# A change to a kernel

A Trainium2 kernel in raw Bass. Each change is traced through the code before it is run; then its result is given, and at the end why.

## The inputs

From the reference program:

~~~python
D_MODEL = 2048
BATCH = 1
SEQ = 256
DEPTH = 1
MLA_HEADS = 8
MLA_Q_RANK = 512
MLA_KV_RANK = 256
MLA_NOPE = 128
MLA_ROPE = 64
MLA_V = 128
ROPE_THETA = 10000.0
Q_BLOCK = 128
GLA_HEADS = 4
GLA_DK = D_MODEL // 2 // GLA_HEADS
GLA_DV = D_MODEL // GLA_HEADS
GLA_GATE_RANK = 16
GLA_TAU = 16.0
GLA_CHUNK = 64
D_FF = 5632
CONV_WIDTH = 3
EPS = 1e-6
IN_SIZES = (MLA_Q_RANK, MLA_KV_RANK, MLA_ROPE,
            GLA_HEADS * GLA_DK, GLA_HEADS * GLA_DK, GLA_HEADS * GLA_DV,
            GLA_GATE_RANK, GLA_HEADS * GLA_DV,
            D_MODEL, D_MODEL)
IN_OFFSETS = tuple(int(v) for v in np.cumsum(IN_SIZES)[:-1])
D_IN = int(sum(IN_SIZES))
kernel_name = 'hybrid_mla_gla_convffn_block'
_drawn_inputs = setup_inputs
def setup_inputs(seed: int = 0) -> dict:
    key = jax.random.key(seed)
    ks = jax.random.split(key, 24)
    def dense(k, shape):
        return jax.random.normal(k, (DEPTH,) + shape, jnp.float32) * (shape[0] ** -0.5)
    def gain(k, n):
        return 1.0 + 0.02 * jax.random.normal(k, (DEPTH, n), jnp.float32)
    def bias(k, n):
        return 0.01 * jax.random.normal(k, (DEPTH, n), jnp.float32)
    return {
        'x': jax.random.normal(ks[0], (BATCH, SEQ, D_MODEL), jnp.float32),
        'c': jax.random.normal(ks[1], (BATCH, D_MODEL), jnp.float32),
        'positions': jnp.broadcast_to(jnp.arange(SEQ, dtype=jnp.int32), (BATCH, SEQ)),
        'w_ada': dense(ks[2], (D_MODEL, 6 * D_MODEL)),
        'b_ada': bias(ks[3], 6 * D_MODEL),
        'g_pre_mix': gain(ks[4], D_MODEL),
        'w_in': dense(ks[5], (D_MODEL, D_IN)),
        'g_q_lat': gain(ks[6], MLA_Q_RANK),
        'w_q_up': dense(ks[7], (MLA_Q_RANK, MLA_HEADS * (MLA_NOPE + MLA_ROPE))),
        'g_kv_lat': gain(ks[8], MLA_KV_RANK),
        'w_kv_up': dense(ks[9], (MLA_KV_RANK, MLA_HEADS * (MLA_NOPE + MLA_V))),
        'w_gla_gate_up': dense(ks[10], (GLA_GATE_RANK, GLA_HEADS * GLA_DK)),
        'b_gla_gate': bias(ks[11], GLA_HEADS * GLA_DK),
        'g_gla_out': gain(ks[12], GLA_DV),
        'w_branch_a': dense(ks[13], (MLA_HEADS * MLA_V, D_MODEL)),
        'w_branch_b': dense(ks[14], (GLA_HEADS * GLA_DV, D_MODEL)),
        'w_mix_out': dense(ks[15], (D_MODEL, D_MODEL)),
        'g_post_mix': gain(ks[16], D_MODEL),
        'g_pre_ffn': gain(ks[17], D_MODEL),
        'w_ffn_up': dense(ks[18], (D_MODEL, 2 * D_FF)),
        'conv_w': jax.random.normal(ks[19], (DEPTH, CONV_WIDTH, 2 * D_FF), jnp.float32) * (CONV_WIDTH ** -0.5),
        'conv_b': bias(ks[20], 2 * D_FF),
        'w_ffn_down': dense(ks[21], (D_FF, D_MODEL)),
        'g_post_ffn': gain(ks[22], D_MODEL),
    }
def setup_inputs(seed=0):
    import zlib
    import numpy as np
    out = dict(_drawn_inputs(seed))
    spreads = {}
    factors = {'g_q_lat': 8.0,
     'g_kv_lat': 8.0,
     'b_gla_gate': 8.0,
     'g_gla_out': 27.17,
     'g_post_mix': 5.118,
     'g_pre_ffn': 13.495,
     'conv_b': 31.135,
     'g_post_ffn': 22.482}
    for name, (base, spread) in spreads.items():
        noise = np.random.default_rng([zlib.crc32(name.encode()), seed]).standard_normal(out[name].shape)
        drawn = base * np.exp(spread * noise) if base else spread * noise
        out[name] = __import__('jax').numpy.asarray(drawn.astype(out[name].dtype))
    for name, factor in factors.items():
        out[name] = (out[name] * factor).astype(out[name].dtype)
    return out
~~~

## The kernel

This version passes the check below. Parts that the changes do not touch are left out, as marked.

~~~python
from contextlib import ExitStack
import numpy as np
import concourse.bass as bass
from concourse import mybir
P = 128
F32 = mybir.dt.float32
F32R = mybir.dt.float32r
I32 = mybir.dt.int32
U8 = mybir.dt.uint8
ALU = mybir.AluOpType
ACT = mybir.ActivationFunctionType
AX = mybir.AxisListType.X
D = 2048
S = 256
NT = S // P
H = 8
NOPE, ROPE, VD = 128, 64, 128
QR, KVR = 512, 256
GH = 4
DK, DV = D // 2 // GH, D // GH
GR = 16
TAU = 16.0
FF = 5632
KT = D // P
EPS = 1e-6
THETA = 10000.0
C_Q = 0
C_KV = C_Q + QR
C_KR = C_KV + KVR
C_GQ = C_KR + ROPE
C_GK = C_GQ + GH * DK
C_GV = C_GK + GH * DK
C_LR = C_GV + GH * DV
C_OG = C_LR + GR
C_GA = C_OG + GH * DV
C_GB = C_GA + D
UC = 512
AC = 1024
RING = 4
ADA_BLOCK = D // P * (D // AC)
MLA_SCALE = float(NOPE + ROPE) ** -0.5
GLA_SCALE = float(DK) ** -0.5
LEVELS = 9
V_BADA, V_C, V_GPRE = 0, 96, 112
V_GQ, V_GKV, V_BGLA, V_GOUT, V_GFFN, V_CB = 128, 132, 134, 142, 146, 162
V_CW = 256
V_END = V_CW + 3 * 2 * FF // P
GROUPS = ([("misc", 8, 2), ("qlat", 8, 2)] + [("gq", 8, 2)] * 2
# ... lines 49 to 52 left out
def starts(name):
    u = t = p = 0
    a = 2 * ADA_BLOCK
    for kind, nu, nt in GROUPS:
        if kind == name:
            return u, t, p, a
        u, t, p = u + nu, t + nt, p + nu // 2 - 1
        if nu in (4, 8) and a < 6 * ADA_BLOCK:
            a += nu // 2
    return u, t, p, a
UNITS = starts("end")[0]
FIRST_OF = {g[0]: starts(g[0]) for g in GROUPS}
HALVES = {"mix": 0, "down": 8}
BANKS = 4
def level_masks():
    j, i = np.arange(P)[:, None], np.arange(P)[None, :]
    out = [i == j]
    for lv in range(1, LEVELS - 1):
        h = 1 << (lv - 1)
        out.append((i // (2 * h) == j // (2 * h)) & (j % (2 * h) < h) & (i % (2 * h) >= h))
    return np.concatenate(out, axis=1).astype(np.int32)
def constants():
    ident = np.eye(P, dtype=np.float32)
    rot = np.zeros((P, P), np.float32)
    for b in (0, ROPE):
        for m in range(ROPE // 2):
            rot[b + m + ROPE // 2, b + m] = -1.0
            rot[b + m, b + m + ROPE // 2] = 1.0
    q, k = np.arange(P)[:, None], np.arange(P)[None, :]
    causal = np.where(k <= q, 0.0, -1e30).astype(np.float32)
    inv = 1.0 / (np.float32(THETA) ** (np.arange(0, ROPE, 2, dtype=np.float32) / np.float32(ROPE)))
    inv = np.tile(inv.astype(np.float32), 4)[:, None]
    return np.ascontiguousarray(np.concatenate([ident, rot, causal, inv], axis=1))
def build(nc, ap, out):
# ... lines 87 to 90 left out
    with ctx:
        def sb(name, shape, dt):
            return ctx.enter_context(nc.sbuf_tensor(name, shape, dt))
        def sem(name):
            return ctx.enter_context(nc.semaphore(name))
# ... lines 96 to 113 left out
        def at(kb, name, shape, dt, size_kb):
            words = 1
            for n in shape[1:]:
                words *= n
            assert words * 4 <= size_kb * 1024 and (kb + size_kb) * 1024 <= cap_kb, name
            with nc.sbuf_tensor(name + "_before", [P, max(kb, 0) * 256 + 8], F32):
                with nc.sbuf_tensor(name, shape, dt) as t:
                    pass
            return t
# ... lines 123 to 126 left out
        B = 16
        cap_kb = (B + 137) * 1024
        ht = at(B + 0, "ht", [P, KT, 2, S], F32R, 32)
        ot = at(B + 32, "ot", [P, H, 2, S], F32R, 16)
# ... lines 131 to 148 left out
        lat_s = at(B + 54, "lat_s", [P, 6, 2, S], F32R, 12)
# ... lines 150 to 192 left out
        ps = ctx.enter_context(nc.psum_tensor("ps", [P, 8, UC], F32))
# ... lines 194 to 231 left out
        gate_row, gg_ready = sem("gate_row"), sem("gg_ready")
# ... lines 233 to 235 left out
        conv_first, gelu_done, hid_ready, hid_hi, hid_lo = (
            sem("conv_first"), sem("gelu_done"), sem("hid_ready"), sem("hid_hi"), sem("hid_lo"))
        sum_f, rms_f, out_ready = sem("sum_f"), sem("rms_f"), sem("out_ready")
        def halves(t, h):
            v = t[:, :, :].rearrange("p d (b s h) -> p (d b) s h", s=2, h=h)
            return v[:, :, 0, :], v[:, :, 1, :]
        def spread(col, like):
            return col.to_broadcast(list(like.shape))
        class Steps:
            def __init__(self, eng, s):
                self.eng, self.s, self.n = eng, s, 0
            def mark(self, ins):
                ins.then_inc(self.s, 1)
                self.n = self.n + 1
            def wait(self):
                self.eng.wait_ge(self.s, self.n)
        block = ctx.enter_context(nc.Block())
        @block.sync
        def _(sp):
            def load_unit(u, r, src):
                if not isinstance(u, int) or u >= RING:
                    sp.wait_ge(lo_done, u - (RING - 1))
                sp.dma_start(raw[:, r], src).then_inc(raw_loaded[r], 16)
            def load_ada(a, r, src):
                if not isinstance(a, int) or a >= RING:
                    sp.wait_ge(ada_used, a - (RING - 1))
                sp.dma_start(ada[:, r], src).then_inc(ada_loaded[r], 16)
            def two_kt(w, row0, col0):
                return w[bass.ds(row0, 2 * P), bass.ds(col0, UC)].rearrange("(k p) n -> p k n", p=P)
            def ada_src(block_no, kt, half):
                return w_ada[bass.ds(kt * P, P), bass.ds(block_no * D + half * AC, AC)]
            def group(u0, nu, src, a0=None, a_block=None, a_kt=None, slot0=0):
                for j in range(nu):
                    load_unit(u0 + j, (slot0 + j) % RING, src(j))
                    if a0 is not None and j % 2 == 1:
                        n = j // 2
                        load_ada(a0 + n, n % RING, ada_src(a_block, a_kt + n // 2, n % 2))
            def small(dst, src, loaded=rows_loaded):
                sp.dma_start(dst, src).then_inc(loaded, 16)
            def as_rows(v):
                return v.rearrange("(r c) -> r c", c=P)
            def first_ada(half, i):
                for r in range(RING):
                    a = 2 * KT * half + 4 * i + r
                    load_ada(a, r, ada_src(r % 2, 2 * i + r // 2, half))
            def load_misc(j):
                r = j % RING
                rs = w_in[j * 2 * P:(j + 1) * 2 * P, :].rearrange("(k p) n -> p k n", p=P)
                if j >= RING:
                    sp.wait_ge(lo_done, j - (RING - 1))
                sp.dma_start(raw[:, r, :, 0:320], rs[:, :, C_KV:C_KV + 320]).then_inc(raw_loaded[r], 16)
                sp.dma_start(raw[:, r, :, 320:384], rs[:, :, C_KR:C_KR + ROPE]).then_inc(raw_loaded[r], 16)
                sp.dma_start(raw[:, r, :, 384:512], rs[:, :, C_LR:C_LR + P]).then_inc(raw_loaded[r], 16)
# ... lines 289 to 364 left out
            with sp.Fori(0, 2) as g:
                for n in range(2):
                    group(u0 + 8 * g + 4 * n, 4, lambda j: two_kt(w_branch_a, 256 * j, 2 * UC * g + UC * n),
                          None, None, None, s0)
                    for m in range(2):
                        load_ada(a0 + 4 * g + 2 * n + m, 2 * n + m, ada_src(2, 12 + 2 * g + n, m))
# ... lines 371 to 375 left out
            with sp.Fori(0, 4) as g:
                group(u0 + 8 * g, 8, lambda j: two_kt(w_branch_b, 256 * j, UC * g), a0 + 4 * g, 5, 2 * g, s0)
            sp.wait_ge(og_lo, 4)
            sp.dma_start(x_again[:], x[0].rearrange("(t p) d -> p t d", p=P)).then_inc(x_again_loaded, 16)
            u0, _, _, a0 = FIRST_OF["mix"]
            with sp.Fori(0, 4) as g:
                group(u0 + 8 * g, 8, lambda j: two_kt(w_mix_out, 256 * j, UC * g), a0 + 4 * g, 5, 8 + 2 * g, s0)
            u0 = FIRST_OF["ffn"][0]
            with sp.Fori(0, 11) as g:
                for part in range(2):
                    group(u0 + 16 * g + 8 * part, 8,
                          lambda j: two_kt(w_ffn_up, 256 * j, part * FF + UC * g), None, None, None, s0)
            for b in range(4):
                c0 = 5 * D + b * UC
                sp.dma_start(brow_f[32 * b:32 * b + 1, :], b_ada[0:1, c0:c0 + UC]).then_inc(bias_f_loaded, 16)
            u0, t0, _, _ = FIRST_OF["down"]
            for n in range(4):
                for j in range(22):
                    load_unit(u0 + 22 * n + j, (s0 + 22 * n + j) % RING, two_kt(w_ffn_down, 256 * j, UC * n))
                    if n == 0 and j == RING:
                        sp.wait_ge(tile_ready, t0)
                        sp.dma_start(gpost_f[:], g_post_ffn[0:1, :].to_broadcast([P, D])).then_inc(post_f_loaded, 16)
            for n in range(4):
                t, c0 = n // 2, (n % 2) * (D // 2)
                sp.wait_ge(out_ready, n + 1)
                sp.dma_start(out[0, t * P:(t + 1) * P, c0:c0 + D // 2], f_tok[:, t, c0:c0 + D // 2])\
                    .then_inc(stored, 16)
            sp.wait_ge(stored, 64)
        @block.tensor
        def _(pe):
            mm = nc.tensor.matmul
            def tile_free(t):
                if not isinstance(t, int) or t >= 4:
                    pe.wait_ge(tile_empty, t - 3)
            def feature_pair(u, t0, kt0, last, moving, slot, first, moving_ready=None, bank0=None):
                pe.wait_ge(lo_done, u + 2)
                if moving_ready is not None:
                    pe.wait_ge(moving_ready, kt0 // 4 + 1)
                bank0 = t0 % BANKS if bank0 is None else bank0
                for b in range(2):
                    if first:
                        tile_free(t0 + b)
                    for f in range(2):
                        o = ps[:, bank0 + b, f * S:(f + 1) * S]
                        cols = slice((2 * b + f) * P, (2 * b + f + 1) * P)
                        for j in range(2):
                            s = (slot + j) % RING
                            for k in range(2):
                                kt = kt0 + 2 * j + k
                                opens = first and f == 0 and j == 0 and k == 0
                                stop = last and j == 1 and k == 1
                                mm(o, w_hi[:, s, k, cols], moving[:, kt, 0], start=opens, stop=False,
                                   skip_group_check=True)
                                mm(o, w_hi[:, s, k, cols], moving[:, kt, 1], start=False, stop=False,
                                   skip_group_check=True)
                                ins = mm(o, w_lo[:, s, k, cols], moving[:, kt, 0], start=False, stop=stop,
                                         skip_group_check=True)
                    if last:
                        ins.then_inc(tile_ready, 1)
                if not last:
                    ins.then_inc(pairs_used, 1)
            def feature_group(u0, t0, nu, moving, slot, kt0=0, moving_ready=None, bank0=None):
                for j in range(0, nu, 2):
                    feature_pair(u0 + j, t0, kt0 + 2 * j, j == nu - 2, moving, (slot + j) % RING, j == 0, moving_ready,
                                 bank0)
            def token_group(u0, t0, nu, still, slot, bank0, still_lo, base=0):
                for j in range(0, nu, 2):
                    first, last = j == 0, j == nu - 2
                    pe.wait_ge(still_lo, base + j + 2)
                    pe.wait_ge(lo_done, u0 + j + 2)
                    for t in range(NT):
                        if first:
                            tile_free(t0 + t)
                        o = ps[:, bank0 + t, :]
                        for i in range(2):
                            s = (slot + j + i) % RING
                            for k in range(2):
                                kt = 2 * (j + i) + k
                                tok = slice(t * P, (t + 1) * P)
                                start = first and i == 0 and k == 0
                                mm(o, still[:, kt, 0, tok], w_hi[:, s, k, :], start=start, stop=False)
                                mm(o, still[:, kt, 0, tok], w_lo[:, s, k, :], start=False, stop=False)
                                ins = mm(o, still[:, kt, 1, tok], w_hi[:, s, k, :], start=False,
                                         stop=last and i == 1 and k == 1)
                        if last:
                            ins.then_inc(tile_ready, 1)
                    if not last:
                        ins.then_inc(pairs_used, 1)
            def mod_columns(n_block, used, bank=4):
                pe.wait_ge(ada_used, used)
                if n_block:
                    pe.wait_ge(mod_ready, n_block)
                for i in range(KT):
                    ins = mm(ps[:, bank, i:i + 1], acc[:, i * P:(i + 1) * P], ones[:, 0:1], start=True, stop=True)
                ins.then_inc(mod_psum, 1)
            pe.wait_ge(first_rows_loaded, 3 * 16)
# ... lines 472 to 477 left out
                                          ident[0:n, 0:n])
            ins.then_inc(rows_t, 1)
            pe.wait_ge(norm_x, 2)
            pe.wait_ge(vec_ready, 1)
            for b in range(8):
                for q in range(4):
                    kt, t = 2 * b + q // 2, q % 2
                    ins = nc.tensor.transpose(ps[:, b, q * P:(q + 1) * P], xn_tok[:, t, kt * P:(kt + 1) * P], ident[:])
                ins.then_inc(xt_psum, 1)
            pe.wait_ge(xt_copied, 8)
            pe.wait_ge(setup_done, 2)
            for half in range(2):
                pe.wait_ge(ada_used, (half + 1) * ADA_BLOCK)
                if half:
                    pe.wait_ge(mod_ready, 1)
                for i in range(KT):
                    src, kt = (acc, acc_2)[i // 8], 8 * half + i % 8
                    ins = mm(ps[:, 4, i:i + 1], src[:, kt * P:(kt + 1) * P], ones[:, 0:1], start=True, stop=True)
                ins.then_inc(mod_psum, 1)
                for j in (4 * half, 4 * half + 2):
                    feature_pair(j, 0, 2 * j, j == 6, ht, j % RING, j == 0, h_lo)
            feature_group(8, 2, 8, ht, 0)
            u0, t0, _, _ = FIRST_OF["gq"]
            feature_group(u0, t0, 8, ht, 0)
            pe.wait_ge(lat_squared, 1)
            pe.wait_ge(mod_ready, 2)
            for n, (f0, nf) in enumerate(((0, 2), (2, 4))):
                for i in range(nf):
                    ins = mm(ps[:, 4, n * S:(n + 1) * S], ones[:], lat_sq[:, f0 + i, :], start=i == 0, stop=i == nf - 1)
            ins.then_inc(lat_summed, 1)
            feature_group(u0 + 8, t0 + 2, 8, ht, 0)
            pe.wait_ge(lat_lo, 1)
            u0, t0, _, _ = FIRST_OF["qup"]
            for g in range(3):
                feature_group(u0 + 2 * g, t0 + 2 * g, 2, lat_s, (u0 + 2 * g) % RING, 2)
            u0, t0, _, _ = FIRST_OF["kup"]
            pe.wait_ge(lo_done, u0 + 2)
            for n in range(8):
                f, s = n % 4, (u0 + n // 4) % RING
                if n % 2 == 0:
                    tile_free(t0 + n // 2)
                o = ps[:, (t0 + n // 2) % BANKS, (n % 2) * S:(n % 2 + 1) * S]
                for k in range(2):
                    cols = slice(f * P, (f + 1) * P)
                    mm(o, w_hi[:, s, k, cols], lat_s[:, k, 0], start=n % 2 == 0 and k == 0, stop=False,
                       skip_group_check=True)
                    mm(o, w_hi[:, s, k, cols], lat_s[:, k, 1], start=False, stop=False, skip_group_check=True)
                    ins = mm(o, w_lo[:, s, k, cols], lat_s[:, k, 0], start=False, stop=k == 1, skip_group_check=True)
                if n % 2 == 1:
                    ins.then_inc(tile_ready, 1)
            u0, t0, _, _ = FIRST_OF["vup"]
            pe.wait_ge(lo_done, u0 + 2)
            for n in range(4):
                half, t = n // 2, n % 2
                s = (u0 + half) % RING
                tile_free(t0 + n)
                tok = slice(t * P, (t + 1) * P)
                o = ps[:, (t0 + n) % BANKS, :]
                for k in range(2):
                    mm(o, lat_s[:, k, 0, tok], w_hi[:, s, k, :], start=k == 0, stop=False)
                    mm(o, lat_s[:, k, 0, tok], w_lo[:, s, k, :], start=False, stop=False)
                    ins = mm(o, lat_s[:, k, 1, tok], w_hi[:, s, k, :], start=False, stop=k == 1)
                ins.then_inc(tile_ready, 1)
            def rope_rotate():
                pe.wait_ge(tile_empty, FIRST_OF["kup"][1])
                pe.wait_ge(lat_rms, 1)
                for i in range(4):
                    mm(ps[:, 4 + i // 2, (i % 2) * S:(i % 2 + 1) * S], rot[:], q_rope_in[:, i, :], start=True, stop=True)
                mm(ps[:, 6, 0:S], rot[:], k_rope_in[:], start=True, stop=True).then_inc(rot_ready, 1)
            def scores(h):
                if h == 0:
# ... lines 549 to 553 left out
                for t in range(NT):
                    o = ps[:, 4, t * P:t * P + (t + 1) * P]
                    tok, keys = slice(t * P, (t + 1) * P), slice(0, (t + 1) * P)
                    mm(o, q_nope[:, h, tok], k_nope[:, h, keys], start=True, stop=False)
                    ins = mm(o, q_rope[p0:p0 + ROPE, h // 2, tok], k_rope[p0:p0 + ROPE, keys], start=False, stop=True)
                ins.then_inc(scores_ready, 1)
            def transpose_probs(h):
                pe.wait_ge(probs_ready, h + 1)
                if h:
                    pe.wait_ge(pt_copied, h)
                for i in range(3):
                    ins = nc.tensor.transpose(ps[:, 5, i * P:(i + 1) * P], probs[:, h % 3, i * P:(i + 1) * P], ident[:])
                ins.then_inc(pt_ready, 1)
            def context(h):
                pe.wait_ge(pt_copied, h + 1)
                if h:
                    pe.wait_ge(ctx_lo, h)
                else:
                    pe.wait_ge(tile_empty, FIRST_OF["gk"][1])
                hv = slice(h * VD, (h + 1) * VD)
                mm(ps[:, 6, 0:S], v_mla[:, 0, hv], probs_t[:, h % 2, 0:S], start=True, stop=False)
                mm(ps[:, 6, P:S], v_mla[:, 1, hv], probs_t[:, h % 2, S:3 * P], start=False, stop=True)\
                    .then_inc(ctx_ready, 1)
            def mla_at(step):
                h, odd = step // 2, step % 2
                if not odd:
                    if h < H:
                        scores(h)
                    if 0 <= h - 2 < H:
                        context(h - 2)
                elif 0 <= h - 1 < H:
                    transpose_probs(h - 1)
            def gate_preact(n):
                if n == 0:
                    pe.wait_ge(ctx_lo, H)
                    pe.wait_ge(gate_w_loaded, 16)
                else:
                    pe.wait_ge(gate_pre, 4)
                for i in range(4):
                    ft = 4 * n + i
                    ins = mm(ps[:, 6 + i // 2, (i % 2) * S:(i % 2 + 1) * S], w_gate[0:GR, ft * P:(ft + 1) * P],
                             lr_t[0:GR, :], start=True, stop=True)
                ins.then_inc(gate_psum, 1)
# ... lines 597 to 633 left out
            def gla_norm_sum(hd):
                pe.wait_ge(og_squared, hd + 1)
                for i in range(4):
                    ins = mm(ps[:, 4 + hd // 2, (hd % 2) * S:(hd % 2 + 1) * S], ones[:], o_sq[:, i, :],
                             start=i == 0, stop=i == 3)
                ins.then_inc(og_summed, 1)
# ... lines 640 to 649 left out
            for g in range(4):
                for j in range(0, 8, 2):
                    first, last = j == 0, j == 6
                    pe.wait_ge(lo_done, u0 + 8 * g + j + 2)
                    for t in range(NT):
                        if first:
                            tile_free(t0 + 2 * g + t)
                        o = ps[:, (t0 + 2 * g + t) % BANKS, :]
                        for i in range(2):
                            s = (s0 + j + i) % RING
                            for k in range(2):
                                kt = 2 * (j + i) + k
                                tok = slice(t * P, (t + 1) * P)
                                mm(o, ht[:, kt, 0, tok], w_hi[:, s, k, :], start=first and i == 0 and k == 0, stop=False)
                                mm(o, ht[:, kt, 0, tok], w_lo[:, s, k, :], start=False, stop=False)
                                ins = mm(o, ht[:, kt, 1, tok], w_hi[:, s, k, :], start=False,
                                         stop=last and i == 1 and k == 1)
                        if last:
                            ins.then_inc(tile_ready, 1)
                    if not last:
                        ins.then_inc(pairs_used, 1)
                    mla_at(step)
                    if step in (19, 20):
                        gate_preact(step - 19)
                    if step == 22:
                        level(0)
                    if g == 2 and first:
                        pe.wait_ge(max_ready, H)
                        mod_columns(2, 3 * ADA_BLOCK)
                    step += 1
            u0, t0, _, _ = FIRST_OF["og"]
            for g in range(4):
                for j in range(0, 8, 2):
                    feature_pair(u0 + 8 * g + j, t0 + 2 * g, 2 * j, j == 6, ht, (s0 + j) % RING, j == 0)
                    if step % 2 == 1 and 1 <= (step - 23) // 2 <= LEVELS - 1:
                        level((step - 23) // 2)
                    step += 1
            u0, t0, _, _ = FIRST_OF["ga"]
            for g in range(4):
                for j in range(0, 8, 2):
                    feature_pair(u0 + 8 * g + j, t0 + 2 * g, 2 * j, j == 6, ht, (s0 + j) % RING, j == 0)
                    n = step - 40
                    if n < 8:
                        gla_out(n)
                    if n % 2 == 1 and 3 <= n <= 9:
                        if n == 3:
                            pe.wait_ge(mod_ready, 3)
                        gla_norm_sum((n - 3) // 2)
                    if g == 2 and j == 0:
                        pe.wait_ge(og_copied, 7)
                        mod_columns(3, 4 * ADA_BLOCK, 6)
                    step += 1
            pe.wait_ge(og_rms, 1)
            with pe.Fori(2, 4) as g:
                for n in range(2):
                    feature_group(u0 + 16 * g + 8 * n, t0 + 4 * g + 2 * n, 8, ht, s0, bank0=(t0 + 2 * n) % BANKS)
            pe.wait_ge(ctx_lo, H)
            u0, t0, _, _ = FIRST_OF["ba"]
            with pe.Fori(0, 2) as g:
                for n in range(2):
                    feature_group(u0 + 8 * g + 4 * n, t0 + 4 * g + 2 * n, 4, ot, s0, bank0=(t0 + 2 * n) % BANKS)
            def gate_rows(used, brow):
                pe.wait_ge(ada_used, used)
                for b in range(4):
                    cols = slice(b * UC, (b + 1) * UC)
                    mm(ps[:, 4 + b, :], ones[:], acc[:, cols], start=True, stop=False)
                    row = slice(32 * b, 32 * b + 1)
                    ins = mm(ps[:, 4 + b, :], ones[row, :], brow[row, :], start=False, stop=True)
                ins.then_inc(gate_row, 1)
            pe.wait_ge(mod_ready, 4)
            pe.wait_ge(og_copied, 8)
            pe.wait_ge(post_loaded, 16 * 5)
            gate_rows(5 * ADA_BLOCK, brow_m)
            u0, t0, _, _ = FIRST_OF["bb"]
            with pe.Fori(0, 2) as g:
                for n in range(2):
                    feature_group(u0 + 16 * g + 8 * n, t0 + 4 * g + 2 * n, 8, og_s, s0, moving_ready=og_lo,
                                  bank0=(t0 + 2 * n) % BANKS)
            u0, t0, _, _ = FIRST_OF["mix"]
            with pe.Fori(0, 2) as g:
                for n in range(2):
                    token_group(u0 + 16 * g + 8 * n, t0 + 4 * g + 2 * n, 8, merged, s0, (t0 + 2 * n) % BANKS,
                                merged_lo)
            pe.wait_ge(tile_empty, FIRST_OF["ffn"][1])
            pe.wait_ge(gg_ready, 1)
            pe.wait_ge(norm_1, 2)
            for b in range(8):
                for q in range(4):
                    kt, t = 2 * b + q // 2, q % 2
                    ins = nc.tensor.transpose(ps[:, b, q * P:(q + 1) * P], xn1[:, t, kt * P:(kt + 1) * P], ident[:])
                ins.then_inc(x1t_psum, 1)
            pe.wait_ge(h2_hi, 2)
            pe.wait_ge(h2_ready, 2)
            u0, t0, _, _ = FIRST_OF["ffn"]
            with pe.Fori(0, 11) as g:
                for part in range(2):
                    feature_group(u0 + 16 * g + 8 * part, t0 + 4 * g + 2 * part, 8, h2t, s0, moving_ready=h2_lo,
                                  bank0=(t0 + 2 * part) % BANKS)
            pe.wait_ge(bias_f_loaded, 16 * 4)
            gate_rows(6 * ADA_BLOCK, brow_f)
            u0, t0, _, _ = FIRST_OF["down"]
            with pe.Fori(0, 2) as g:
                for n in range(2):
                    token_group(u0 + 44 * g + 22 * n, t0 + 4 * g + 2 * n, 22, hid, (s0 + 22 * n) % RING,
                                (t0 + 2 * n) % BANKS, hid_lo, 1)
        @block.scalar
        def _(act):
            A = nc.scalar.activation
            own = Steps(act, act_step)
            def split(u, slot, loaded, free_sem, free_at):
                act.wait_ge(raw_loaded[slot], loaded)
                if free_sem is not None:
                    act.wait_ge(free_sem, free_at)
                A(w_hi[:, slot], raw[:, slot], ACT.Copy).then_inc(hi_done, 1)
            def loads(u):
                u_q, u_k = FIRST_OF["qup"][0], FIRST_OF["gk"][0]
                return 3 if u < 8 else 2 if u_q <= u < u_k else 1
            total = [0] * (UNITS + 1)
            for u in range(UNITS):
                total[u] = loads(u) * 16 + (total[u - RING] if u >= RING else 0)
            def split_at(u0, j, t0, p0, nu=8, nt=2, g=None, per=8):
                u = u0 + 2 + j
                if u >= UNITS:
                    return
                loaded = total[u] if g is None else total[u] + g * (16 * per // RING)
                free = ((pairs_used, p0 + (j - 2) // 2 + 1) if j < nu else (tile_ready, t0 + nt) if j < nu + 2
                        else (pairs_used, p0 + nu // 2))
                split(u, u % RING, loaded, *free)
            def two_tiles(bank):
                return ps[:, bank, :].rearrange("p (k t) -> p k t", k=2)
            def empty(t, dst, bank, func=ACT.Copy, scale=1.0):
                act.wait_ge(tile_ready, t + 1)
                src = two_tiles(bank) if len(dst.shape) == 3 else ps[:, bank, :]
                A(dst, src, func, scale=scale).then_inc(tile_empty, 1)
            nc.scalar.preload_act_table(ACT.Silu)
# ... lines 785 to 808 left out
            def input_hi(half):
                act.wait_ge(mod_ready, half + 1)
                act.wait_ge(xt_copied, 8)
                for kt in range(8 * half, 8 * half + 8):
                    ins = A(ht[:, kt, 0], xn_t[:, kt], ACT.Identity, bias=mod[:, 0, kt:kt + 1],
                            scale=mod[:, 1, kt:kt + 1])
                    if kt % 4 == 3:
                        ins.then_inc(h_hi, 1)
# ... lines 817 to 821 left out
            input_hi(1)
            def features(u0, t0, p0, dst, nu=8, g=None, per=8, beside=None, j0=2, func=ACT.Copy, scale=1.0, bank0=None):
                for j in range(j0, nu):
                    split_at(u0, j, t0, p0, nu, 2, g, per)
                    if beside is not None and j % 2 == 1:
                        beside()
                for j in (nu, nu + 1):
                    split_at(u0, j, t0, p0, nu, 2, g, per)
                for b in range(2):
                    empty(t0 + b, dst(b), (t0 % BANKS if bank0 is None else bank0) + b, func, scale)
                if beside is not None:
                    beside()
            def pair_of(buf, k0):
                return lambda b: buf[:, k0 + 2 * b:k0 + 2 * b + 2]
# ... lines 836 to 846 left out
            for j in range(2, 8):
                split_at(u0 + 8, j, t0 + 2, p0 + 3)
                if j == 5:
                    act.wait_ge(lat_normed, 1)
                    A(lat_s[:, :, 0], lat[:], ACT.Copy).then_inc(lat_hi, 1)
            for j in (8, 9):
                split_at(u0 + 8, j, t0 + 2, p0 + 3)
# ... lines 854 to 871 left out
            def exps(h):
                act.wait_ge(max_ready, h + 1)
                k = h % 3
                for t in range(NT):
                    part = probs[:, k, t * P:t * P + (t + 1) * P]
                    ins = A(part, part, ACT.Exp, bias=soft[:, k, t:t + 1], scale=MLA_SCALE,
                            accum_out=soft[:, k, 2 + t:3 + t])
                    ins.then_inc(exp_done, 1)
            def copy_probs(h):
                act.wait_ge(pt_ready, h + 1)
                if h >= 2:
                    act.wait_ge(ctx_ready, h - 1)
                A(probs_t[:, h % 2], ps[:, 5, 0:3 * P], ACT.Copy).then_inc(pt_copied, 1)
            def context_hi(h):
                act.wait_ge(ctx_ready, h + 1)
                A(ot[:, h, 0], ps[:, 6, 0:S], ACT.Copy).then_inc(ctx_hi, 1)
            def mla_at(step):
                h, odd = step // 2, step % 2
                if odd:
                    if h < H:
                        exps(h)
                    if 0 <= h - 2 < H:
                        context_hi(h - 2)
                elif 0 <= h - 2 < H:
                    copy_probs(h - 2)
            def log_gate():
                act.wait_ge(gate_pre, 8)
                own.mark(A(dec[:], suf[:], ACT.Abs))
                own.wait()
                own.mark(A(dec[:], dec[:], ACT.Exp, scale=-1.0))
                own.wait()
                A(dec[:], dec[:], ACT.Ln, bias=ones[:, 0:1]).then_inc(gate_soft, 1)
            def decays(lv):
                h = 1 << (lv - 1)
                if lv > 1:
                    act.wait_ge(scan_ready, lv - 1)
                    act.wait_ge(qk_ready, lv - 1)
                else:
                    act.wait_ge(decay_ready, 1)
                d0, d1 = halves(dec, h)
                A(d1, halves(pre, h)[1], ACT.Exp)
                A(d0, halves(suf, h)[0], ACT.Exp).then_inc(dec_ready, 1)
            def gla_copy(pr):
                act.wait_ge(og_psum, pr + 1)
                A(o_gla[:, 2 * pr:2 * pr + 2, :], ps[:, 6 + pr % 2, :].rearrange("p (k t) -> p k t", k=2), ACT.Copy)\
                    .then_inc(og_copied, 1)
            def gla_square(hd):
                act.wait_ge(og_copied, 2 * hd + 2)
                if hd:
                    act.wait_ge(og_summed, hd)
                A(o_sq[:], o_gla[:, 4 * hd:4 * hd + 4], ACT.Square).then_inc(og_squared, 1)
# ... lines 923 to 964 left out
            for q in range(4):
                A(og_s[:, 4 * q:4 * q + 4, 0], o_gla[:, 4 * q:4 * q + 4], ACT.Copy).then_inc(og_hi, 1)
            def splits(u0, t0, p0, nu, g, per):
                for j in range(2, nu + 2):
                    split_at(u0, j, t0, p0, nu, 2, g, per)
# ... lines 970 to 1024 left out
                def split_ffn(part, j):
                    split_at(u0 + 8 * part, j, t0 + 4 * g + 2 * part, p0 + 6 * g + 3 * part, 8, 2, g, 16)
                def tap(part, n):
                    ft = part * (FF // P) + 4 * g + n
                    bank = (t0 + 2 * part + n // 2) % BANKS
                    if n % 2 == 0:
                        act.wait_ge(tile_ready, t0 + 4 * g + 2 * part + n // 2 + 1)
                    if part == 0 and n == 0:
                        act.wait_ge(hid_ready, 2 * g + 1)
                    dst = conv_a[:, n] if part == 0 else conv_v[:, n]
                    ins = A(dst, ps[:, bank, (n % 2) * S:(n % 2 + 1) * S], ACT.Identity,
                            bias=vec[:, bass.ds(V_CB + ft, 1)], scale=vec[:, bass.ds(V_CW + 2 * (2 * FF // P) + ft, 1)])
                    if n % 2 == 1:
                        ins.then_inc(conv_first, 1)
                def gelu(b):
                    act.wait_ge(tile_empty, t0 + 4 * g + b + 1)
                    part = conv_a[:, 2 * b:2 * b + 2]
                    A(part, part, ACT.Gelu_apprx_tanh).then_inc(gelu_done, 1)
                def hidden_hi(b):
                    act.wait_ge(hid_ready, 2 * g + b + 2)
                    A(hid[:, bass.ds(4 * g + 2 * b, 2), 0], hid_f[:, b], ACT.Copy).then_inc(hid_hi, 1)
# ... lines 1046 to 1073 left out
        def _(dve):
            V = nc.vector
            own = Steps(dve, dve_step)
            def chain(ins):
                own.mark(ins)
                own.wait()
            def split(u, slot):
                dve.wait_ge(hi_done, u + 1)
                V.tensor_tensor(w_lo[:, slot], raw[:, slot], w_hi[:, slot].bitcast(F32), ALU.subtract)\
                    .then_inc(lo_done, 1)
            def ada_unit(a, slot, kt, half, loaded, guard=True, dst=acc):
                dve.wait_ge(ada_loaded[slot], loaded)
                if guard:
                    dve.wait_ge(ada_used, a - 1)
                part = dst[:, half * AC:(half + 1) * AC]
                if isinstance(kt, int) and kt == 0:
                    ins = V.tensor_scalar(part, ada[:, slot], c_act[:, 0:1], None, ALU.mult)
                else:
                    ins = V.scalar_tensor_tensor(part, ada[:, slot], c_act[:, bass.ds(kt, 1)], part, ALU.mult, ALU.add)
                ins.then_inc(ada_used, 1)
            def two_tiles(bank):
                return ps[:, bank, :].rearrange("p (k t) -> p k t", k=2)
            def split_at(u0, j, g=None, per=8):
                u = u0 + 2 + j
                if u < UNITS:
                    split(u if g is None else u + per * g, u % RING)
            def ada_at(a, n, kt, g=None, per=8):
                if a is None:
                    return
                av = a + n if g is None else a + n + (per // 2) * g
                loaded = 16 * ((a + n) // RING + 1)
                if g is not None:
                    loaded = loaded + 16 * (per // 2 // RING) * g
                ada_unit(av, (a + n) % RING, kt + n // 2, n % 2, loaded)
            def inner(u0, nu, a=None, kt=None, g=None, per=8, beside=None, j0=2):
                for j in range(j0, nu):
                    split_at(u0, j, g, per)
                    if j % 2 == 1:
                        ada_at(a, j // 2 - 1, kt, g, per)
                        if beside is not None:
                            beside()
            def features(u0, nu, a=None, kt=None, g=None, per=8, beside=None, j0=2):
                inner(u0, nu, a, kt, g, per, beside, j0)
                for j in (nu, nu + 1):
                    split_at(u0, j, g, per)
                ada_at(a, nu // 2 - 1, kt, g, per)
                if beside is not None:
                    beside()
# ... lines 1122 to 1136 left out
            dve.wait_ge(c_ready, 1)
            def take_mod(n, dst, base, bank=4):
                dve.wait_ge(mod_psum, n + 1)
                return V.tensor_tensor(mod[:, dst], ps[:, bank, 0:KT], vec[:, base:base + KT], ALU.add)
            def one_plus_times(dst, gain):
                return V.scalar_tensor_tensor(mod[:, dst], mod[:, dst], 1.0, vec[:, gain:gain + KT], ALU.add, ALU.mult)
            def first_ada(half, i, r):
                a = ADA_BLOCK * half + 4 * i + r
                ada_unit(a, r, 2 * i + r // 2, half, 16 * (8 * half + i + 1), not isinstance(a, int) or a >= 2,
                         (acc, acc_2)[r % 2])
            def take_first_mod(half):
                dve.wait_ge(mod_psum, half + 1)
                k0 = 8 * half
                for n in range(2):
                    own.mark(V.tensor_tensor(mod[:, n, k0:k0 + 8], ps[:, 4, 8 * n:8 * n + 8],
                                             vec[:, V_BADA + n * KT + k0:V_BADA + n * KT + k0 + 8], ALU.add))
                own.wait()
                V.scalar_tensor_tensor(mod[:, 1, k0:k0 + 8], mod[:, 1, k0:k0 + 8], 1.0,
                                       vec[:, V_GPRE + k0:V_GPRE + k0 + 8], ALU.add, ALU.mult).then_inc(mod_ready, 1)
                dve.wait_ge(mod_ready, half + 1)
            def input_f(q):
                for kt in range(4 * q, 4 * q + 4):
                    ins = V.tensor_scalar(h_f[:, kt], xn_t[:, kt], mod[:, 1, kt:kt + 1], mod[:, 0, kt:kt + 1],
                                          ALU.mult, ALU.add)
                ins.then_inc(h_ready, 1)
            def input_lo(q):
                dve.wait_ge(h_hi, q + 1)
                dve.wait_ge(h_ready, q + 1)
                ks = slice(4 * q, 4 * q + 4)
                V.tensor_tensor(ht[:, ks, 1], h_f[:, ks], ht[:, ks, 0].bitcast(F32), ALU.subtract).then_inc(h_lo, 1)
            for i in range(3):
                for r in range(RING):
# ... lines 1169 to 1237 left out
                def diagonal(v):
                    return v.rearrange("p (a b) -> p a b", b=2 * P)[:, :, 0:P]
# ... lines 1240 to 1245 left out
            def normalise(h):
                dve.wait_ge(exp_done, 2 * h + 2)
                k = h % 3
                chain(V.reciprocal(soft[:, k, 4:6], soft[:, k, 2:4]))
                V.tensor_scalar(probs[:, k, 0:P], probs[:, k, 0:P], soft[:, k, 4:5], None, ALU.mult)
                V.tensor_scalar(probs[:, k, P:3 * P], probs[:, k, P:3 * P], soft[:, k, 5:6], None, ALU.mult)\
                    .then_inc(probs_ready, 1)
            def context_lo(h):
                dve.wait_ge(ctx_hi, h + 1)
                V.tensor_tensor(ot[:, h, 1], ps[:, 6, 0:S], ot[:, h, 0].bitcast(F32), ALU.subtract).then_inc(ctx_lo, 1)
            def mla_at(step):
                h, odd = step // 2, step % 2
                if odd:
                    if h < H:
                        mask_and_max(h)
                    if 0 <= h - 2 < H:
                        context_lo(h - 2)
                elif 0 <= h - 1 < H:
                    normalise(h - 1)
            def gate_bias(n):
                dve.wait_ge(gate_psum, n + 1)
                for i in range(4):
                    ft = 4 * n + i
                    V.tensor_scalar(suf[:, ft], ps[:, 6 + i // 2, (i % 2) * S:(i % 2 + 1) * S],
                                    vec[:, V_BGLA + ft:V_BGLA + ft + 1], None, ALU.add).then_inc(gate_pre, 1)
            def log_decay():
                dve.wait_ge(gate_soft, 1)
                chain(V.scalar_tensor_tensor(pre[:], suf[:], 0.0, dec[:], ALU.min, ALU.subtract))
                V.tensor_scalar(pre[:], pre[:], 1.0 / TAU, None, ALU.mult)
                V.memset(suf[:], 0.0).then_inc(decay_ready, 1)
                dve.wait_ge(decay_ready, 1)
            def products(lv):
                h = 1 << (lv - 1)
                dve.wait_ge(dec_ready, lv)
                dve.wait_ge(level_ready, lv)
                V.tensor_tensor(halves(qk, h)[1], halves(q_gla, h)[1], halves(dec, h)[1], ALU.mult)
                V.tensor_tensor(halves(qk, h)[0], halves(k_gla, h)[0], halves(dec, h)[0], ALU.mult).then_inc(qk_ready, 1)
            def select(lv):
                dve.wait_ge(level_ready, lv + 1)
                def by_head(b, n=P):
                    return ps[:, b, 0:GH * n].rearrange("p (h n) -> p h n", h=GH)
# ... lines 1287 to 1293 left out
                    def second(v):
                        return v.rearrange("p (b s h) -> p b s h", s=2, h=h)[:, :, 1]
# ... lines 1296 to 1335 left out
            def column(buf, n):
                return buf[:, bass.ds(n, 1)].rearrange("p o t -> p (o t)")
# ... lines 1338 to 1366 left out
            with dve.Fori(0, 2) as g:
                for n in range(2):
                    features(u0 + 4 * n, 4, a0 + 2 * n, 12 + 2 * g + n, g)
                    for b in range(2):
                        t = t0 + 4 * g + 2 * n + b
                        dve.wait_ge(tile_ready, t + 1)
                        dst = gate_a[:, bass.ds(8 * g + 4 * n + 2 * b, 2)]
                        V.tensor_tensor(dst, two_tiles((t0 + 2 * n + b) % BANKS), dst, ALU.mult).then_inc(tile_empty, 1)
            dve.wait_ge(tile_empty, FIRST_OF["bb"][1])
            def gate_gain(n, dst, gpost):
                dve.wait_ge(gate_row, n + 1)
                for b in range(4):
                    cols = slice(b * UC, (b + 1) * UC)
                    ins = V.tensor_tensor(dst[:, cols], ps[:, 4 + b, :], gpost[:, cols], ALU.mult)
                ins.then_inc(gg_ready, 1)
            dve.wait_ge(post_loaded, 16 * 5)
            dve.wait_ge(gate_row, 1)
# ... lines 1384 to 1404 left out
            with dve.Fori(0, 2) as g:
                for n in range(2):
                    a, kt = a0 + 4 * n, 8 + 4 * g + 2 * n
                    inner(u0 + 8 * n, 8, a, kt, g, 16)
                    for t in range(NT):
# ... lines 1410 to 1415 left out
                        cols = bass.ds(2 * UC * g + UC * n, UC)
                        V.tensor_tensor(x1[:, t, cols], ps[:, bank, :], gg_m[:, cols], ALU.mult).then_inc(tile_empty, 1)
            V.tensor_reduce(stat[:, 16:18], stat[:, 8:16].rearrange("p (t n) -> p t n", t=2), AX, ALU.add)\
                .then_inc(sum_f, 1)
# ... lines 1420 to 1444 left out
            for n, s in enumerate((hid_ready, hid_lo)):
                V.memset(hid_f[:, 0, 0, n:n + 1], 0.0).then_inc(s, 1)
            dve.wait_ge(hid_lo, 1)
            u0, t0, _, _ = FIRST_OF["ffn"]
            n0 = own.n
            for j in (2, 3):
                split_at(u0, j)
            with dve.Fori(0, FF // UC) as g:
# ... lines 1453 to 1470 left out
                def hidden(b):
                    dve.wait_ge(gelu_done, 2 * g + b + 1)
                    dve.wait_ge(tile_empty, t0 + 4 * g + 2 + b + 1)
                    V.tensor_tensor(hid_f[:, b], conv_a[:, 2 * b:2 * b + 2], conv_v[:, 2 * b:2 * b + 2], ALU.mult)\
                        .then_inc(hid_ready, 1)
                def hidden_lo(b):
                    dve.wait_ge(hid_hi, 2 * g + b + 1)
                    kts = bass.ds(4 * g + 2 * b, 2)
                    V.tensor_tensor(hid[:, kts, 1], hid_f[:, b], hid[:, kts, 0].bitcast(F32), ALU.subtract)\
                        .then_inc(hid_lo, 1)
                for part in range(2):
                    for j in range(4, 10):
# ... lines 1483 to 1522 left out
        def _(pool):
            nc.gpsimd.memset(eps_t[:], EPS).then_inc(setup_done, 1)
            nc.gpsimd.memset(ones[:], 1.0).then_inc(setup_done, 1)
            pool.wait_ge(gate_psum, 1)
            nc.gpsimd.memset(attn0[:], 0.0).then_inc(attn_zero, 1)
            nc.gpsimd.memset(attn1[:], 0.0).then_inc(attn_zero, 1)
            for lv in range(1, LEVELS - 1):
                h = 1 << (lv - 1)
                p0, p1 = halves(pre, h)
                s0, _ = halves(suf, h)
                pool.wait_ge(dec_ready, lv)
                nc.gpsimd.tensor_tensor(s0, s0, spread(p1[:, :, h - 1:h], s0), ALU.add).then_inc(suffix_ready, 1)
                pool.wait_ge(suffix_ready, lv)
                nc.gpsimd.tensor_tensor(p1, p1, spread(p0[:, :, h - 1:h], p1), ALU.add).then_inc(scan_ready, 1)
                pool.wait_ge(scan_ready, lv)
def kernel(**inputs):
# ... lines 1539 to 1548 left out
    for n, a in arrays.items():
        t = nc.dram_tensor(n, a.shape, mybir.dt.from_np(a.dtype), kind="ExternalInput").ap()
        args.append(t[0] if n[3:].startswith("w_") else t)
    out = nc.dram_tensor("out", (1, S, D), F32, kind="ExternalOutput").ap()
# ... lines 1553 to 1556 left out
~~~

## The check

Each version is built for the chip and then run in the instruction-level simulator with its race detector on. The run must end, and the outputs must be finite and agree with the reference within bounds. A version can fail by a data race, a semaphore race, a deadlock, NaN or inf, wrong values, a read of memory that it has not written, or a refusal by the build. The simulator fills memory that was never written with NaN and refuses most reads of bytes that still belong to an earlier tile. The race detector takes semaphore waits and drains, with what follows from them, as order. Queue order serves between TensorE's matmuls and transposes, except in the row-tile case below; on another engine it does not order a compute instruction's write after an earlier compute instruction's read, whatever the distance. It also counts as data races, when nothing orders them, two engines on one PSUM bank and 32-partition quadrant, reads included; two matmuls from different row tiles of one tiling mode into one bank and quadrant; and two Pool instructions in which different Q7 cores both read or both write the same 16 partitions, the cores being counted from each operand's start partition. A wait on an engine's compute instruction covers its earlier compute instructions. Most reads of SBUF or PSUM bytes last written under another tensor's name are refused, padding included.

## Change 1, to the kernel above

~~~diff
--- before.py
+++ after.py
@@ -407,7 +407,9 @@
             def tile_free(t):
                 if not isinstance(t, int) or t >= 4:
                     pe.wait_ge(tile_empty, t - 3)
-            def feature_pair(u, t0, kt0, last, moving, slot, first, moving_ready=None, bank0=None):
+            def pace(still, bank):
+                mm(ps[:, bank, 0:64], still[:, 1, 0, 0:P], still[:, 0, 0, 0:64], start=True, stop=True)
+            def feature_pair(u, t0, kt0, last, moving, slot, first, moving_ready=None, bank0=None, paced=False):
                 pe.wait_ge(lo_done, u + 2)
                 if moving_ready is not None:
                     pe.wait_ge(moving_ready, kt0 // 4 + 1)
@@ -415,6 +417,8 @@
                 for b in range(2):
                     if first:
                         tile_free(t0 + b)
+                        if paced and b == 0:
+                            pace(moving, bank0)
                     for f in range(2):
                         o = ps[:, bank0 + b, f * S:(f + 1) * S]
                         cols = slice((2 * b + f) * P, (2 * b + f + 1) * P)
@@ -434,15 +438,18 @@
                         ins.then_inc(tile_ready, 1)
                 if not last:
                     ins.then_inc(pairs_used, 1)
-            def feature_group(u0, t0, nu, moving, slot, kt0=0, moving_ready=None, bank0=None):
+            def feature_group(u0, t0, nu, moving, slot, kt0=0, moving_ready=None, bank0=None, paced=True):
                 for j in range(0, nu, 2):
                     feature_pair(u0 + j, t0, kt0 + 2 * j, j == nu - 2, moving, (slot + j) % RING, j == 0, moving_ready,
-                                 bank0)
-            def token_group(u0, t0, nu, still, slot, bank0, still_lo, base=0):
+                                 bank0, paced)
+            def token_group(u0, t0, nu, still, slot, bank0, still_lo, base=0, paced=False):
                 for j in range(0, nu, 2):
                     first, last = j == 0, j == nu - 2
                     pe.wait_ge(still_lo, base + j + 2)
                     pe.wait_ge(lo_done, u0 + j + 2)
+                    if paced and j % 8 == 2:
+                        pe.wait_ge(gg_ready, 2)
+                        pace(still, 7)
                     for t in range(NT):
                         if first:
                             tile_free(t0 + t)
@@ -509,7 +516,7 @@
             pe.wait_ge(lat_lo, 1)
             u0, t0, _, _ = FIRST_OF["qup"]
             for g in range(3):
-                feature_group(u0 + 2 * g, t0 + 2 * g, 2, lat_s, (u0 + 2 * g) % RING, 2)
+                feature_group(u0 + 2 * g, t0 + 2 * g, 2, lat_s, (u0 + 2 * g) % RING, 2, paced=g == 0)
             u0, t0, _, _ = FIRST_OF["kup"]
             pe.wait_ge(lo_done, u0 + 2)
             for n in range(8):
@@ -744,14 +751,14 @@
             with pe.Fori(0, 11) as g:
                 for part in range(2):
                     feature_group(u0 + 16 * g + 8 * part, t0 + 4 * g + 2 * part, 8, h2t, s0, moving_ready=h2_lo,
-                                  bank0=(t0 + 2 * part) % BANKS)
+                                  bank0=(t0 + 2 * part) % BANKS, paced=part == 0)
             pe.wait_ge(bias_f_loaded, 16 * 4)
             gate_rows(6 * ADA_BLOCK, brow_f)
             u0, t0, _, _ = FIRST_OF["down"]
             with pe.Fori(0, 2) as g:
                 for n in range(2):
                     token_group(u0 + 44 * g + 22 * n, t0 + 4 * g + 2 * n, 22, hid, (s0 + 22 * n) % RING,
-                                (t0 + 2 * n) % BANKS, hid_lo, 1)
+                                (t0 + 2 * n) % BANKS, hid_lo, 1, n == 1)
         @block.scalar
         def _(act):
             A = nc.scalar.activation
~~~

### Trace

1. The hunks, in order.
 - Hunk 1: new `pace(still, bank)`, one matmul into `ps[:, bank, 0:64]` from `still[:, 1, 0, 0:P]` (stationary) and `still[:, 0, 0, 0:64]` (moving), start and stop both set. `feature_pair` gains `paced=False`.
 - Hunk 2: inside `feature_pair`, after `tile_free(t0)`, `pace(moving, bank0)` when `paced` and `b == 0`.
 - Hunk 3: `feature_group` gains `paced=True` and passes it on. `token_group` gains `paced=False`; at `j % 8 == 2` it waits `gg_ready >= 2` and paces into bank 7.
 - Hunk 4: the qup groups are paced only for g = 0.
 - Hunk 5: the ffn groups are paced for part 0, the down groups for n = 1.

2. Arguments and shapes. `feature_group` passes `..., j == 0, moving_ready, bank0, paced`, matching `feature_pair(..., first, moving_ready, bank0, paced)`. The down call ends `hid_lo, 1, n == 1`, which lands on `still_lo, base, paced`. `mm` is bound before `pace`, and `bank0` is resolved before the loop over b. Stationary is 128 x 128, moving 128 x 64, output 128 x 64 fp32 = 256 bytes at the start of one 2 KiB bank. `ht`, declared `F32R`, is already used both as moving (`feature_pair`) and as stationary (`ht[:, kt, 0, tok]` in the gv loop), so both roles are legal. The same layout `[:, kt, 0/1, ...]` is used for `lat_s`, `ot`, `og_s`, `h2t` and `hid`. Both operands and the output span all 128 partitions, so no row tiling arises.

3. Does the pace in `feature_pair` damage the sums? Its bank is the one that tile t0 takes. The next matmul has b = 0, f = 0, j = 0, k = 0, so `opens` is true: it clears the bank's bits in all four quadrants and overwrites columns 0:256. By the Trainium skill's PSUM page, `first_mm` clears bits over the whole bank, including those of columns 0:64 set by the pace. Columns 256:512 have clear bits, so the first f = 1 matmul overwrites there. The scratch product is gone before any reader gets `tile_ready`. Bank b = 1 gets no pace.

4. Is the bank free when the pace writes it? The misc pairs call `feature_pair` directly, so no pace. `feature_group(8, 2, 8, ht, 0)` uses bank 2, and `tile_free(2)` waits for nothing; the transposes' readers of bank 2 were covered by `pe.wait_ge(xt_copied, 8)` earlier on PE. For t0 = 4, `tile_free(4)` waits `tile_empty >= 1`, the release of tile 0 in bank 0. In the ffn loop, g = 5, part 0: t = t0 + 20, waiting for t0 + 17, the release of tile t0 + 16 in the same bank. At ffn g = 0, bank 2 held transposes; `h2_hi >= 2` and `h2_ready >= 2` stand before, the same waits under which the opening matmul writes columns 0:256 of that bank. The pace's footprint is a subset of the opener's and it stands directly in front of it, behind the same waits. This adds no PSUM hazard.

5. Are `moving[:, 0:2, 0]` written when the pace reads them? The opening pair normally reads kt 0 to 3, but qup starts at kt0 = 2, so the pace there reads different blocks.
 - `ht`: PE passed `h_lo` up to 4 in the misc pairs, and `input_lo` waits `h_hi`. Closed.
 - `lat_s`, qup g = 0: kt 0 and 1 high. `A(lat_s[:, :, 0], lat[:], ACT.Copy)` writes all six blocks in one instruction before `lat_hi`. PE waits `lat_lo >= 1`. The low half's writer is in left-out lines (`latents_at`); kup reads `lat_s[:, k, 0]` for k = 0, 1 with no wait added for `lat_s`, so the same edge likely covers those blocks.
 - `ot`: `ctx_lo >= H` precedes ba; `context_lo` waits `ctx_hi`. Blocks 0 and 1 are complete.
 - `og_s`: `moving_ready` gives `og_lo >= 0 // 4 + 1 = 1`, the quarter kt 0..3, and the same pair reads those high blocks itself.
 - `h2t`: `h2_lo >= 1` in the pair, plus `h2_hi >= 2`; again blocks the pair itself reads.

6. Could a pace read come after someone reuses its input? In the feature groups the pace is followed by real reads of the same `moving` at the same j, and any engine waiting for their `pairs_used` or `tile_ready` covers the earlier pace. For `lat_s`, kup and vup still read blocks 0 and 1 later. The last trips, ga g = 3 and ffn g = 10, behave alike.

7. The down groups, n = 1: j runs 0, 2, ..., 20; `j % 8 == 2` holds at 2, 10, 18. Each pace reads `hid[:, 0:2, 0]`. At j = 2, `hid_lo >= 1 + 2 + 2 = 5`; one count is the memset, and the counts from `hidden_lo` each cover two blocks behind `hid_hi`, so blocks 0 and 1 are done at count 2. At j = 10 and 18 the pace re-reads blocks 0 and 1 after the last real read of them in that group. For g = 0 the whole of `hid` is needed again by g = 1. For g = 1 a buffer over `hid` written only after the final tiles would wait `tile_ready`, which follows the pace at j = 18; one written earlier would already hit the n = 0 group's reads or the n = 1 group's own open reads of later blocks. Only a buffer that takes in block 0 or 1, released by a `pairs_used` of this group, would differ; the printed waits on `pairs_used` serve `w_hi` splits only.

8. Does writing bank 7 there hit DVE? `gate_rows(6 * ADA_BLOCK, brow_f)` fills banks 4 to 7 and raises `gate_row` to 2. `gate_gain(1, ...)` waits for that and reads banks 4 to 7, and its last instruction, the bank 7 read, raises `gg_ready`. The pace waits `gg_ready >= 2`, so every read of bank 7 by DVE has ended. The down tiles sit in banks 0 to 3, so the start flag in bank 7 clears none of their bits; at j = 2 the groups open in banks t0 + 2 and t0 + 3 modulo 4 are safe. The product in bank 7 has no later printed reader.

9. Can the new wait hang? The increments come from `gate_gain` only in the printed lines, one per call, in DVE order, so 2 has a single meaning. The call for n = 1 stands in left-out lines. It needs `gate_row` 2, issued before the down loop. PE reaches the wait at tile pair n = 1, after all of n = 0 has been issued. The mix loop multiplies by `gg_m` as it empties its first tile; the down loop is expected to use its gain alike, placing `gate_gain(1)` before the first down tile is emptied. Even if that call came after waiting for the n = 0 tiles, their `tile_ready` is already on its way. Only a placement behind something that needs PE's work after that wait, such as the n = 1 tiles, would form a cycle, and nothing printed suggests it. In g = 1 the wait is already met.

10. Values: the scratch products are finite sums of finite activations, and none is read. No SBUF is added and no semaphore is new.

11. Weighing. No fault was found. The riskiest access is the pace into bank 7 during down, closed by `pe.wait_ge(gg_ready, 2)` against the increment on `gate_gain`'s last read. The residual risk is where the unseen `gate_gain(1)` stands and the unseen writer of the low half of `lat_s`. The forecast is a pass.

Verdict before the run: it passes the check (chance of passing: 92 in 100).

### Result

The version passed the check. It also gave the right result on a Trainium2 chip.

## Why change 1 passed

A near version failed with a data race:

~~~text
PsumBankConflict: PSUM bank conflict (core 0): PE WRITE(ps) and the earlier DVE READ(ps) both use PSUM bank 7, partitions 0-31, and nothing orders them: the earlier instruction is DVE instruction #619 and engine PE is only synchronized with DVE instructions through #612.
Prior Instruction I-11269 : DVE TensorTensor out=[dt.float32@gg_m_set+1536:[[2048, 128], [1, 512]]] in=[dt.float32@ps_set+3584:[[4096, 128], [1, 512]], dt.float32@gpost_m_set+1536:[[2048, 128], [1, 512]]] op=AluOpType.mult  update:S[gg_ready]++1
[cut]
~~~

From that version to this one (the hunks that bear on the fault; 3 others are left out):

~~~diff
--- before.py
+++ after.py
@@ -408,5 +408,7 @@
                 if not isinstance(t, int) or t >= 4:
                     pe.wait_ge(tile_empty, t - 3)
-            def feature_pair(u, t0, kt0, last, moving, slot, first, moving_ready=None, bank0=None):
+            def pace(still, bank):
+                mm(ps[:, bank, 0:64], still[:, 1, 0, 0:P], still[:, 0, 0, 0:64], start=True, stop=True)
+            def feature_pair(u, t0, kt0, last, moving, slot, first, moving_ready=None, bank0=None, paced=False):
                 pe.wait_ge(lo_done, u + 2)
                 if moving_ready is not None:
@@ -416,4 +418,6 @@
                     if first:
                         tile_free(t0 + b)
+                        if paced and b == 0:
+                            pace(moving, bank0)
                     for f in range(2):
                         o = ps[:, bank0 + b, f * S:(f + 1) * S]
@@ -435,19 +439,16 @@
                 if not last:
                     ins.then_inc(pairs_used, 1)
-            def pace(still, cols=64):
-                mm(ps[:, 7, 0:cols], still[:, 1, 0, 0:P], still[:, 0, 0, 0:cols], start=True, stop=True)
-            def feature_group(u0, t0, nu, moving, slot, kt0=0, moving_ready=None, bank0=None, paced=False):
+            def feature_group(u0, t0, nu, moving, slot, kt0=0, moving_ready=None, bank0=None, paced=True):
                 for j in range(0, nu, 2):
-                    if paced and j == 2:
-                        pace(moving)
                     feature_pair(u0 + j, t0, kt0 + 2 * j, j == nu - 2, moving, (slot + j) % RING, j == 0, moving_ready,
-                                 bank0)
-            def token_group(u0, t0, nu, still, slot, bank0, still_lo, base=0, cols=0):
+                                 bank0, paced)
+            def token_group(u0, t0, nu, still, slot, bank0, still_lo, base=0, paced=False):
                 for j in range(0, nu, 2):
                     first, last = j == 0, j == nu - 2
                     pe.wait_ge(still_lo, base + j + 2)
                     pe.wait_ge(lo_done, u0 + j + 2)
-                    if cols and j % 8 == 2:
-                        pace(still, cols)
+                    if paced and j % 8 == 2:
+                        pe.wait_ge(gg_ready, 2)
+                        pace(still, 7)
                     for t in range(NT):
                         if first:
@@ -733,5 +732,5 @@
                 for n in range(2):
                     feature_group(u0 + 16 * g + 8 * n, t0 + 4 * g + 2 * n, 8, og_s, s0, moving_ready=og_lo,
-                                  bank0=(t0 + 2 * n) % BANKS, paced=True)
+                                  bank0=(t0 + 2 * n) % BANKS)
             u0, t0, _, _ = FIRST_OF["mix"]
             with pe.Fori(0, 2) as g:
@@ -760,5 +759,5 @@
                 for n in range(2):
                     token_group(u0 + 44 * g + 22 * n, t0 + 4 * g + 2 * n, 22, hid, (s0 + 22 * n) % RING,
-                                (t0 + 2 * n) % BANKS, hid_lo, 1, 64 * n + 64)
+                                (t0 + 2 * n) % BANKS, hid_lo, 1, n == 1)
         @block.scalar
         def _(act):
~~~

The easiest place to break is bank 7 just after a `gate_rows` call. `gate_rows` fills banks 4 to 7, and `gate_gain` then reads them on DVE while PE moves on. The message names such a read: `gg_m` from `ps_set+3584` (7 × 512), with `update:S[gg_ready]++1`. That is the last multiply of the first `gate_gain`.

The near version's `pace` wrote `ps[:, 7, 0:cols]` at `j == 2`, and the "bb" group, which follows `gate_rows(5 * ADA_BLOCK, brow_m)`, had `paced=True`. None of its waits (`lo_done`, `og_lo`, `tile_empty`) is shown to cover DVE #619; the message says PE is synchronised only through #612. The PE instruction is cut off, so "bb" is the likely site.

Here the "bb" pace writes `bank0`, one of banks 0 to 3, behind `tile_free(t0 + b)`. The group's opening matmul then clears that bank's bits and overwrites columns 0:256, so the sums survive. Only the down groups still pace into bank 7, and `pe.wait_ge(gg_ready, 2)` orders that after the second `gate_gain`. Removing only that wait was not run.

The deciding rule, two engines on one bank and quadrant unordered, comes from the check and the message. The Trainium skill's PSUM page calls such an overlap a hardware error.

The trace in hindsight. The forecast was right. Steps 3, 4 and 8 decide it: the pace's columns are overwritten by the opener, its bank is free by the opener's own waits, and bank 7 in down is released by `gg_ready`. Step 4 covers "bb" only through the general `tile_free` argument; it does not work that group's numbers, though that is the likely site of the near failure. Step 5 rested on the left-out writer of the low half of `lat_s` and leaned on kup's existing reads. Step 9 guessed where `gate_gain(1)` stands. The pass settles both doubts: no race was reported on `lat_s`, and the run ended, so the wait for `gg_ready` 2 can be met.

To carry over. When a scratch matmul is added to a PE stream, find the last reader of its PSUM bank on every other engine and the wait that covers it. Writing into the bank of the tile about to open, behind that tile's free wait and ahead of its `start=True`, reuses an order that already exists.
